# A change to a kernel

A Trainium2 kernel in raw Bass. Each change is traced through the code before it is run; then its result is given, and at the end why.

## The inputs

From the reference program:

~~~python
D_MODEL = 1024
BATCH = 1
SEQ = 512
DEPTH = 2
GRID_W = 64
CTX_LEN = 256
N_MIXERS = 2
BLK = 128
WINDOW = 128
ROPE_BASE = 10000.0
EPS = 1e-6
NEG_INF = -1e30
A_HEADS = 16
A_KV_HEADS = 4
A_GROUP = A_HEADS // A_KV_HEADS
A_HEAD_DIM = 64
A_WIDTH = A_HEADS * A_HEAD_DIM
A_KV_WIDTH = A_KV_HEADS * A_HEAD_DIM
A_IN = A_WIDTH + 2 * A_KV_WIDTH + A_WIDTH
B_HEADS = 16
B_NOPE = 64
B_ROPE = 32
B_V = 64
B_Q_RANK = 256
B_KV_RANK = 128
B_WIDTH = B_HEADS * B_V
B_IN = B_Q_RANK + B_KV_RANK + B_ROPE + B_WIDTH
CHUNK = 64
HEAD_DIM = 64
ROPE_THETA = 10000.0
A_Q_HEADS = (D_MODEL // 2) // HEAD_DIM
A_KV_HEADS_2 = A_Q_HEADS // 4
A_WINDOW = 128
A_PREV_CHUNKS = A_WINDOW // CHUNK
B_KEY_DIM = 128
B_VAL_DIM = 128
B_HEADS_2 = (D_MODEL // 2) // B_VAL_DIM
B_BLOCK = 32
C_HEADS = D_MODEL // HEAD_DIM
C_PREV_CHUNKS = 8
REL_CLIP = 128
D_FF = 2816
CONV_WIDTH = 3
A_Q_DIM = A_Q_HEADS * HEAD_DIM
A_KV_DIM = A_KV_HEADS_2 * HEAD_DIM
B_QK_DIM = B_HEADS_2 * B_KEY_DIM
ODD_IN = 3 * C_DIM
def setup_inputs(seed=0):
    out = dict(first_inputs(seed))
    for name, value in second_inputs(seed + 1).items():
        if name != "x":
            out[name + "_2"] = value
    return out
def setup_inputs(seed=0):
    import zlib
    import numpy as np
    out = dict(_drawn_inputs(seed))
    spreads = {}
    factors = {'norm_g_0': 4.621,
     'a_sinks_0': 8.0,
     'norm_g_1': 7.003,
     'b_q_norm_1': 8.0,
     'b_kv_norm_1': 4.59,
     'even_sinks_2': 8.0,
     'hgrn_norm_w_2': 3.477,
     'ffn_conv_b_2': 3.54}
    for name, (base, spread) in spreads.items():
        noise = np.random.default_rng([zlib.crc32(name.encode()), seed]).standard_normal(out[name].shape)
        drawn = base * np.exp(spread * noise) if base else spread * noise
        out[name] = __import__('jax').numpy.asarray(drawn.astype(out[name].dtype))
    for name, factor in factors.items():
        out[name] = (out[name] * factor).astype(out[name].dtype)
    return out
~~~

## The kernel

This version passes the check below. Parts that the changes do not touch are left out, as marked.

~~~python
from contextlib import ExitStack
import numpy as np
import concourse.bass as bass
from concourse import mybir
F32 = mybir.dt.float32
BF16 = mybir.dt.bfloat16
F32R = mybir.dt.float32r
U8 = mybir.dt.uint8
U32 = mybir.dt.uint32
ALU = mybir.AluOpType
ACT = mybir.ActivationFunctionType
AX_X = mybir.AxisListType.X
P = 128
D = 1024
KC = D // P
S = 512
C = 256
R = S + C
NT = S // P
# ... lines 20 to 41 left out
class Signal:
    def __init__(self, sem, name, values, final):
        self.sem, self.name, self.values, self.final, self.n = sem, name, values, final, 0
    def mark(self, *key):
        self.n += 1
        self.values[(self.name, key)] = self.n
        return self.sem, 1
    def __getitem__(self, key):
        key = key if isinstance(key, tuple) else (key,)
        if self.final:
            return self.sem, self.values[(self.name, key)]
        return self.sem, self.values.get((self.name, key), 1)
def build(nc, d, out, band_dram, values, final):
    ctx = ExitStack()
    with ctx:
        def sb(name, shape, dt=F32):
            return ctx.enter_context(nc.sbuf_tensor(name, shape, dt))
        def signal(name):
            return Signal(ctx.enter_context(nc.semaphore(name)), name, values, final)
        ps = ctx.enter_context(nc.psum_tensor("ps", [P, 8, 512], F32))
# ... lines 62 to 75 left out
        GB = over("GB", 0, 5120)
# ... lines 77 to 107 left out
        ctx.enter_context(nc.sbuf_tensor("regions", [P, max(overlays)], F32))
# ... lines 109 to 117 left out
        rotm = sb("rotm", [P, 2, P])
# ... lines 119 to 171 left out
        def rows(name, w, c0, n):
# ... lines 173 to 240 left out
        def ahead(act, key, more):
            upto = min(split_at[key] + more, len(split_keys) - 1)
            while split_done[0] <= upto:
                k = split_keys[split_done[0]]
                if split_done[0] >= SPLIT:
                    act.wait_ge(*grouped[values.get(("last use", split_keys[split_done[0] - SPLIT]), ())])
# ... lines 247 to 253 left out
        def claim(pe, b, *next_readers):
            for sgn, key in readers[b]:
                pe.wait_ge(*sgn[key])
            readers[b] = list(next_readers)
            return ps[:, b, :]
        def lin_bank(key):
            b = LIN[turn["lin"] % len(LIN)]
            turn["lin"] += 1
            values[("bank", key)] = b
            return b
# ... lines 264 to 268 left out
        def bank(key):
            return ps[:, values.get(("bank", key), 0), :]
# ... lines 271 to 281 left out
        def norm_square(act, st, k, src, rows):
            if k >= 2:
                act.wait_ge(*statted[st, k - 2])
            nc.scalar.activation(SQ[:, k % 2, 0:rows], src, ACT.Square).then_inc(*squared.mark(st, k))
# ... lines 286 to 303 left out
                nc.tensor.matmul(ps[:, values[("bank", "warm")], :], identb[:, :], maskb[:, :], start=True, stop=True)
# ... lines 305 to 314 left out
        def norm_spread(pe, st, nt, *next_readers):
            pe.wait_ge(*diag_made[st])
            for a, n in [(0, min(nt, 4))] + ([(4, nt - 4)] if nt > 4 else []):
                b = lin_bank(("rinv", st, a))
                claim(pe, b, *next_readers)
                for i in range(n):
                    ins = nc.tensor.matmul(ps[:, b, i * P:(i + 1) * P], STAT[:, 1, a + i:a + i + 1].to_broadcast([P, P]),
# ... lines 322 to 325 left out
        def score_span(A, r, i):
            tl = A["jobs"][r]["tiles"][i]
            n = 2 * (A["at"](r, i) % 2)
            return ps[:, n:n + 2, :].rearrange("p a b -> p (a b)")[:, tl["off"]:tl["off"] + tl["n"] * P]
        def att_scores(pe, A, r, i):
# ... lines 331 to 333 left out
            for b in (n, n + 1):
                claim(pe, b, (exp_made, (A["name"], r, i)))
# ... lines 336 to 341 left out
            for bk, ms in banks.items():
                for q, (c0, w, lhs, rhs) in enumerate(ms):
                    ins = nc.tensor.matmul(ps[:, bk, c0 % 512:c0 % 512 + w], lhs, rhs,
                                           start=(q == 0), stop=(q == len(ms) - 1), skip_group_check=True)
            ins.then_inc(*scores_made.mark(A["name"], r, i))
        def att_max(dve, A, r, i):
# ... lines 348 to 356 left out
            nc.vector.tensor_scalar(nb, MX[:, t % 4:t % 4 + 1], -A["scale"],
                                    NSINK[:, job["sink"]:job["sink"] + 1], ALU.mult, ALU.min)\
# ... lines 359 to 373 left out
        def att_rcp(dve, A, r):
# ... lines 375 to 377 left out
            if A["jobs"][r]["sink"] is not None:
                dve.wait_ge(*sink_made[A["name"], r])
                chain(dve, dve_step, nc.vector.tensor_tensor(SUM[:, a:a + 2, 0:nq], SUM[:, a:a + 2, 0:nq],
                                                             ESK[:, a:a + 2, 0:nq], ALU.add))
            nc.vector.reciprocal(RCP[:, a:a + 2, 0:nq], SUM[:, a:a + 2, 0:nq]).then_inc(*rcp_made.mark(A["name"], r))
        def att_spread(pe, A, r):
            key = ("bc", A["name"], r)
            b = t_bank(key)
            claim(pe, b, (bc_made, (A["name"], r)))
            pe.wait_ge(*rcp_made[A["name"], r])
            for i in range(A["jobs"][r]["nq"]):
                for h in (r - 1, r):
                    p0 = HD * (h % 2)
                    ins = nc.tensor.matmul(ps[p0:p0 + HD, b, i * P:(i + 1) * P],
# ... lines 392 to 394 left out
        def att_spread_keep(act, A, r):
# ... lines 396 to 399 left out
            nc.scalar.activation(A["bc"][:, 0:w], bank(("bc", A["name"], r))[:, 0:w], ACT.Copy)\
                .then_inc(*bc_made.mark(A["name"], r))
        def att_turn(pe, A, r, i):
            t = A["at"](r, i)
            pe.wait_ge(*exp_made[A["name"], r, i])
            for g, (first, blks, eng) in enumerate(A["jobs"][r]["tiles"][i]["lots"]):
                key = (A["name"], r, i, g)
                b = t_bank(("t",) + key)
                claim(pe, b, (pt_dve if eng == "dve" else pt_act, key))
                for q in range(len(blks)):
                    ins = nc.tensor.transpose(ps[:, b, q * P:(q + 1) * P],
                                              PB[:, t % 4, (first + q) * P:(first + q + 1) * P], ident[:, :])
                ins.then_inc(*turned.mark(*key))
        def att_keep(eng_name, A, r, i):
            for g, (first, blks, eng) in enumerate(A["jobs"][r]["tiles"][i]["lots"]):
# ... lines 415 to 423 left out
                src = bank(("t",) + key)[:, 0:len(blks) * P].rearrange("p (b q) -> p b q", q=P)
# ... lines 425 to 428 left out
        def att_pv(pe, A, r, q0, q1):
            n = len(A["jobs"][r]["pv"])
            if q0 == 0:
                claim(pe, 7, (o_made, (A["name"], A["jobs"][r]["pair"])))
# ... lines 433 to 436 left out
            for q in range(q0, q1):
                for h in (r - 1, r):
# ... lines 439 to 441 left out
                    ins = nc.tensor.matmul(ps[p0:p0 + HD, 7, a:z], v, PT[at][:, blk, q0_ + a:q0_ + z], start=(q == 0),
# ... lines 443 to 491 left out
        def att_pool(pool, A):
            for t in range(A["steps"]):
                if t in A["spread_at"]:
# ... lines 495 to 497 left out
                    nc.gpsimd.tensor_tensor(g, g, A["bc"][:, 0:g.shape[-1]], ALU.mult)\
# ... lines 499 to 570 left out
        def rope_products(dve, key, src, cos, sin, n, swap):
# ... lines 572 to 574 left out
            nc.vector.tensor_tensor(TMP[0:kp, 3, 0:n], src, cos, ALU.mult).then_inc(*dve_out.mark("cosed", *key))
            dve.wait_ge(*dve_out[("swapped",) + key])
            nc.vector.tensor_tensor(TMP[0:kp, 2, 0:n], TMP[0:kp, 2, 0:n], sin, ALU.mult)\
                .then_inc(*dve_out.mark("sinned", *key))
        def rope_sum(dve, key, dsts, n):
            dve.wait_ge(*dve_out[("sinned",) + key])
            for dst, p0, p1 in dsts:
                ins = nc.vector.tensor_tensor(dst, TMP[p0:p1, 2, 0:n], TMP[p0:p1, 3, 0:n], ALU.add)
# ... lines 583 to 607 left out
        e_i = part(15872, 2048).rearrange("p (t n) -> p t n", n=S)
# ... lines 609 to 623 left out
        def a_jobs():
            jobs = []
            for m in range(8):
                for seg in ("lat", "ctx"):
                    for hh in range(2):
# ... lines 629 to 632 left out
                        if seg == "lat":
                            for i in range(NT):
                                q = a_q2[m % 2][:, hh, i * P:(i + 1) * P]
                                lo, hi = max(i - 1, 0), min(i + 2, NT)
# ... lines 637 to 646 left out
                            pv += [(b, max(b - 1, 0) * P, min(b + 2, NT) * P, v(b)) for b in range(NT)]
# ... lines 648 to 661 left out
        def a_keep(dve, job, r):
# ... lines 663 to 666 left out
            chain(dve, dve_step, nc.vector.tensor_tensor(g, ps[:, 7, 0:nr], g, ALU.mult))
            two_parts(dve, a_oh[:, m, r0:r0 + nr], a_ol[:, m, r0:r0 + nr], g, ("A", (m, seg)))
        fill_at = {int(2.6 * f): f for f in range(len(fillers) + 1)}
        def a_fill_pe(pe, t):
# ... lines 671 to 673 left out
            if r and r % KC == 0:
                l, g, _ = fillers[r - KC]
                b = t_bank(("mods", l, g))
                claim(pe, b, (dve_out, ("mod", l, g)))
                pe.wait_ge(*dve_out["mrow", r - 1])
                for h in range(2):
                    ins = nc.tensor.matmul(ps[:, b, 8 * h:8 * h + 8], MROW[:, h * P:(h + 1) * P], sel8[:, :],
                                           start=True, stop=True)
                ins.then_inc(*grouped.mark("mods", l, g))
            if r < len(fillers):
                key = ("ada",) + fillers[r]
                b = t_bank(key)
                claim(pe, b, (dve_out, ("mrow", r)))
                landed_wait(pe, key)
                w, k = raw_slot(key), fillers[r][2]
                for j in range(4):
                    ins = nc.tensor.matmul(ps[32 * j:32 * j + 32, b, 0:256], SIL[:, k, :],
# ... lines 691 to 693 left out
        def a_fill_dve(dve, t):
# ... lines 695 to 697 left out
            if r and r % KC == 0:
                l, g, _ = fillers[r - KC]
                dve.wait_ge(*grouped["mods", l, g])
                src = bank(("mods", l, g))[:, 0:16].rearrange("p (h j s) -> p j h s", h=2, s=2)
                at = VCOL[f"ada_b_{l}"] + 8 * g
                for j in range(2):
                    ins = nc.vector.tensor_tensor(
                        MODS[:, l, 8 * g:8 * g + 8, j].rearrange("p (j h) -> p j h", h=2), src[:, :, :, j],
                        COL[:, at:at + 8].rearrange("p (j h) -> p j h", h=2), ALU.add)
                ins.then_inc(*dve_out.mark("mod", l, g))
            if r < len(fillers):
                key = ("ada",) + fillers[r]
                dve.wait_ge(*grouped[key])
                if fillers[r][2] == 0:
                    if r:
                        dve.wait_ge(*grouped["mods", *fillers[r - KC][:2]])
                    ins = nc.vector.tensor_copy(MROW[:, :], bank(key)[:, 0:256])
                else:
                    dve.wait_ge(*dve_out["mrow", r - 1])
                    ins = nc.vector.tensor_tensor(MROW[:, :], MROW[:, :], bank(key)[:, 0:256], ALU.add)
# ... lines 718 to 725 left out
        def b_jobs():
            jobs = []
            for m in range(16):
                p0 = HD * (m % 2)
                tiles = []
                for i in range(NT):
# ... lines 732 to 736 left out
                jobs.append({"nq": NT, "tiles": tiles, "pv": pv, "sink": None, "p0": p0, "pair": (m // 2, "lat")})
# ... lines 738 to 740 left out
        def b_keep(dve, job, r):
            g = b_gate(job)
            dve.wait_ge(*gated["B", r])
            nc.vector.tensor_tensor(g, ps[:, 7, :], g, ALU.mult).then_inc(*o_made.mark("B", job["pair"]))
        def b_prep_pe(pe, m, i):
            if i == 0:
                b = t_bank(("bq", m))
                claim(pe, b, (act_out, ("raw", "bq", m)))
                for k in range(2):
                    ins = nc.tensor.matmul(ps[0:96, b, :], b_uq[:, k, m * 96:(m + 1) * 96], b_cq[:, k, :],
                                           start=(k == 0), stop=(k == 1))
                ins.then_inc(*grouped.mark("bq", m))
            elif i < 3:
                a, n = ((0, S), (S, C))[i - 1]
                b = t_bank(("bk", m, a))
                claim(pe, b, (act_out, ("bk", m, a)))
                nc.tensor.matmul(ps[0:HD, b, 0:n], b_ukv[:, m * P:m * P + HD], b_ckv[:, a:a + n],
                                 start=True, stop=True).then_inc(*grouped.mark("bk", m, a))
        def b_prep_act(act, m, i):
            if i == 0:
# ... lines 761 to 763 left out
                nc.scalar.activation(b_raw[0:96, m % 2, :], bank(("bq", m))[0:96, :], ACT.Copy, scale=96 ** -0.5)\
                    .then_inc(*act_out.mark("raw", "bq", m))
            elif i < 3:
# ... lines 767 to 770 left out
                nc.scalar.activation(b_k[0:HD, m % 2, a:a + n], bank(("bk", m, a))[0:HD, 0:n], ACT.Copy)\
# ... lines 772 to 787 left out
        def e_jobs():
            jobs = []
            for m in range(4):
                for hh in range(2):
# ... lines 792 to 794 left out
                    for i in range(NT):
# ... lines 796 to 802 left out
                    for b in range(NT):
                        pv += [(b, b * P, (b + 1) * P, v(b))]
                        if b + 1 < NT:
                            pv += [(b, (b + 1) * P, (b + 2) * P, v(b))]
                    jobs.append({"nq": NT, "tiles": tiles, "pv": pv, "sink": 16 + 2 * m + hh, "p0": p0,
                                 "pair": (m, "lat")})
            return jobs
        def scaled_parts(dve, name, job, r, hi, lo):
            dve.wait_ge(*bc_made[name, r])
            chain(dve, dve_step, nc.vector.tensor_tensor(OT, ps[:, 7, :], BC, ALU.mult))
# ... lines 813 to 818 left out
        def o_jobs():
            jobs = []
            for m in range(16):
                p0 = HD * (m % 2)
                tiles = []
                for i in range(NT):
# ... lines 825 to 828 left out
                pv = [(b, b * P, S, o_v[:, b, m * HD:(m + 1) * HD]) for b in range(NT)]
                jobs.append({"nq": NT, "tiles": tiles, "pv": pv, "sink": None, "p0": p0, "pair": (m // 2, "lat")})
# ... lines 831 to 859 left out
        def o_wait(pe, r, i):
            if i == 0:
                pe.wait_ge(*pool_out["band low", r])
# ... lines 863 to 870 left out
        def sync_program(sp):
# ... lines 872 to 874 left out
            sp.wait_ge(consts_in, 16 * values.get("nconst", 1))
            for k in range(8):
                sp.dma_start(ada0(k), d["ada_w_0"][k * P:(k + 1) * P, 0:2 * D]).then_inc(ada_in[k // 2], 16)
            for n, (key, src, kc, w, _) in enumerate(panels):
                if n >= RAW:
# ... lines 880 to 882 left out
                    else:
                        sp.wait_ge(*grouped[values.get(("last use", last[0]), ())])
# ... lines 885 to 887 left out
            for t in range(NT):
                sp.dma_start(out[0, t * P:(t + 1) * P, :], OUTB[:, t * D:(t + 1) * D]).then_inc(stored, 16)
            sp.wait_ge(stored, 16 * NT)
        def gpsimd_program(pool):
# ... lines 892 to 901 left out
            nc.gpsimd.tensor_copy(ext[:, 0:384], ext[:, 384:385].to_broadcast([16, 384]))\
                .then_inc(*pool_out.mark("ext"))
            pool.wait_ge(*pool_out["ext"])
# ... lines 905 to 907 left out
            att_pool(pool, ATT_A)
            pool.wait_ge(*dve_out["roped", "aq", 7])
            pool.dma_start(ROPE[:, :, :], d["k_rope_b"]).then_inc(rope_in[1], 16)
            split_low(pool, ("a_o", 7))
            pool.wait_ge(*x_made["ao", 7, "ctx"])
            pool.dma_start(b_ukv, d["b_w_ukv_1"]).then_inc(heads_in, 16)
            pool.dma_start(b_uq, d["b_w_uq_1"].rearrange("(k p) n -> p k n", p=P)).then_inc(heads_in, 16)
            split_low(pool, ("b_g", 7))
            att_pool(pool, ATT_B)
            pool.wait_ge(*dve_out["roped", "bq", 15])
# ... lines 918 to 924 stand in the diff
            pool.wait_ge(*split_lo[("o_q", 7),])
            for m in range(16):
                if m >= 2:
                    pool.wait_ge(*scores_made["O", m - 2, 3])
                pool.dma_start(o_band[:, m % 2, :], band_row(m)).then_inc(band_in[m % 2], 16)
                pool.wait_ge(band_in[m % 2], 16 * (m // 2 + 1))
                nc.gpsimd.memset(o_band[64:P, m % 2, 448:512], NEG).then_inc(*pool_out.mark("band", m))
                pool.wait_ge(*pool_out["band", m])
                nc.gpsimd.tensor_copy(o_bh[:, m % 2, :], o_band[:, m % 2, :]).then_inc(*pool_out.mark("band high", m))
                pool.wait_ge(*pool_out["band high", m])
                nc.gpsimd.tensor_tensor(o_bl[:, m % 2, :], o_band[:, m % 2, :], o_bh[:, m % 2, :].bitcast(F32),
                                        ALU.subtract).then_inc(*pool_out.mark("band low", m))
                pool.wait_ge(*pool_out["band low", m])
# ... lines 938 to 949 left out
        def tensor_program(pe):
            pe.wait_ge(consts_in, 16 * values.get("nconst", 1))
            pe.wait_ge(*const_made["o3"])
            pe.wait_ge(*dve_out["vr_zero"])
            claim(pe, 7, (dve_out, ("cols",)))
            for t, vs in enumerate(VEC_TILES):
                k = sum(n for _, n in vs)
                ins = nc.tensor.transpose(ps[:, 7, t * P:t * P + k], VR[0:k, t, :], ident[0:k, 0:k])
            ins.then_inc(*vec_turned.mark(0))
            pe.wait_ge(rows_in, 16 * 6)
            for t in range(6):
                for hf in range(2):
                    b = lin_bank(("xt", t, hf))
                    claim(pe, b, (act_out if hf else dve_out, ("xt", t, hf)))
                    for c in range(4):
                        ins = nc.tensor.transpose(ps[:, b, c * P:(c + 1) * P],
# ... lines 966 to 969 left out
            claim(pe, lin_bank("ada0"), (act_out, ("mrow0",)))
            for k in range(8):
                if k % 2 == 0:
                    pe.wait_ge(ada_in[k // 2], 32)
                for g in range(4):
                    ins = nc.tensor.matmul(ps[32 * g:32 * g + 32, values[("bank", "ada0")], :], SIL[:, k, :],
# ... lines 976 to 981 left out
            claim(pe, 7, (dve_out, ("modcols",)))
            pe.wait_ge(*act_out["mrow0"])
            for c in range(4):
                ins = nc.tensor.matmul(ps[:, 7, 8 * c:8 * c + 8], mrow0[:, c * P:(c + 1) * P], sel8[:, :],
# ... lines 986 to 1003 left out
            for t in range(NT):
                for hf in range(2):
                    b = lin_bank(("out", t, hf))
                    claim(pe, b, (act_out if hf else dve_out, ("out", t)))
                    for c in range(4):
                        ins = nc.tensor.transpose(ps[:, b, c * P:(c + 1) * P],
# ... lines 1010 to 1018 left out
        def lin(pe, stage, key, m, h_, segs, *reader_of, ready=None, split=True):
# ... lines 1020 to 1025 left out
            for name, r0, nr in segs:
                gk = (stage, m, name)
                b = lin_bank(gk)
                claim(pe, b, *[f(m, name) for f in reader_of])
                if ready:
                    for k in range(8):
                        pe.wait_ge(*ready(k))
                        if split:
                            ins = split_product(ps[:, b, 0:nr], lambda k: (wh[:, k, :], wl[:, k, :]), h_(r0, nr), [k],
                                                k == 0, k == 7)
                        else:
                            ins = nc.tensor.matmul(ps[:, b, 0:nr], w[:, k, :], h_(r0, nr)(k), start=(k == 0), stop=(k == 7))
                elif split:
                    ins = split_product(ps[:, b, 0:nr], lambda k: (wh[:, k, :], wl[:, k, :]), h_(r0, nr), range(8))
                else:
                    for k in range(8):
                        ins = nc.tensor.matmul(ps[:, b, 0:nr], w[:, k, :], h_(r0, nr)(k), start=(k == 0), stop=(k == 7))
# ... lines 1043 to 1045 left out
        def lin_pair(pe, two, h_, segs, ready):
            outs = []
            for stage, key, m, reader_of in two:
                pe.wait_ge(*split_lo[key,])
                for name, r0, nr in segs:
                    b = lin_bank((stage, m, name))
                    claim(pe, b, reader_of(m, name))
                    outs.append((stage, key, m, name, r0, nr, b))
            for k in range(8):
                pe.wait_ge(*ready(k))
                for stage, key, m, name, r0, nr, b in outs:
                    wh, wl = parts_of(key)
                    ins = split_product(ps[:, b, 0:nr], lambda k: (wh[:, k, :], wl[:, k, :]), h_(r0, nr), [k],
# ... lines 1059 to 1063 left out
        def lin_rows(pe, stage, name, c, nn, tiles, reader):
            for t in tiles:
                claim(pe, lin_bank((stage, t)), reader(t))
            for hf in range(2):
# ... lines 1068 to 1070 left out
                for t in tiles:
                    b = values[("bank", (stage, t))]
                    hs = h_at(t * P, P)
                    ins = split_product(ps[:, b, 0:nn], lambda k: hs(4 * hf + k), lambda k: (wh[:, k, :], wl[:, k, :]),
# ... lines 1075 to 1100 left out
        def mixer_b_pe(pe):
# ... lines 1102 to 1118 left out
            for t in range(6):
                for hf in range(2):
                    b = lin_bank(("bv", t, hf))
                    claim(pe, b, (act_out if hf else dve_out, ("bv", t, hf)))
                    nc.tensor.matmul(ps[:, b, :], b_ckv[:, t * P:(t + 1) * P], wkv[:, hf * 8:hf * 8 + 8, HD:P],
# ... lines 1124 to 1138 left out
        def even_pe(pe):
# ... lines 1140 to 1149 left out
            for i in range(2):
                lin_rows(pe, f"ei{i}", "e_i", i, 256, range(4), lambda t: (act_out, (f"ei{i}", t)))
# ... lines 1152 to 1167 left out
        g_vb = GB[:, 0:1024].rearrange("p (b n) -> p b n", n=512)
        g_ke = GB[:, 1024:1536].rearrange("p (t n) -> p t n", n=P)
# ... lines 1170 to 1173 left out
        def hgrn_pe(pe):
            for n in range(4):
                b = lin_bank(("ket", n))
                claim(pe, b, (act_out, ("ket", n)))
                pe.wait_ge(*dve_out["ke", n])
                for t in range(NT):
                    ins = nc.tensor.transpose(ps[:, b, t * P:(t + 1) * P], e_f[:, n, t * P:(t + 1) * P], ident[:, :])
                ins.then_inc(*grouped.mark("ket", n))
                b = lin_bank(("gs", n))
                claim(pe, b, (dve_out, ("gs", n)))
                pe.wait_ge(*dve_out["kd", n])
                pe.wait_ge(*dve_out["qd", n])
                for t in range(NT):
                    ins = nc.tensor.matmul(ps[:, b, t * P:(t + 1) * P], e_kd[:, n, t * P:(t + 1) * P],
# ... lines 1188 to 1199 stand in the diff
                        norm_spread(pe, f"g{n - 1}", 4, (dve_out, ("hg_n", n - 1)))
                claim(pe, 7, (dve_out, ("go", n)))
                pe.wait_ge(*dve_out["gs", n])
                for t in range(NT):
                    nc.tensor.matmul(ps[:, 7, t * P:(t + 1) * P], e_i[:, t, n * P:(n + 1) * P], g_s[:, t, :],
                                     start=(t == 0), stop=False, skip_group_check=True)
                for t in range(NT):
                    pe.wait_ge(*dve_out["st", n, t])
                    for b4 in range(4):
                        b = 4 * t + b4
                        ins = nc.tensor.matmul(ps[:, 7, b * 32:(b + 1) * 32], g_st[:, b, :],
# ... lines 1211 to 1215 left out
        def ffn_pe(pe, l):
            before, after = ("s02", "s03") if l == 0 else ("s12", "s13")
            for what, i in ffn_order():
# ... lines 1219 to 1228 left out
                for m in range(8):
# ... lines 1230 to 1232 left out
                    b = lin_bank(gk)
                    claim(pe, b, (dve_out, ("part", l, i, m)))
                    for k in range(n):
# ... lines 1236 to 1238 left out
                        ins = split_product(ps[:, b, :], lambda k: (wh[:, k, :], wl[:, k, :]),
# ... lines 1240 to 1258 left out
        def copy_out(act, dst, key, done, func=ACT.Copy, scale=1.0, src=None):
            act.wait_ge(*grouped[key])
            nc.scalar.activation(dst, src if src is not None else bank(key)[:, 0:dst.shape[-1]], func, scale=scale)\
                .then_inc(*act_out.mark(*done))
        def scalar_program(act):
# ... lines 1264 to 1274 left out
            load(rotm[:, :, :], d["k_rot"])
# ... lines 1276 to 1281 left out
            values["nconst"] = nconst[0]
# ... lines 1283 to 1288 left out
            for t in range(6):
                act.wait_ge(*x_turned[t, 1])
                nc.scalar.activation(XC[:, 4:8, t * P:(t + 1) * P],
                                     bank(("xt", t, 1)).rearrange("p (c q) -> p c q", q=P), ACT.Copy)\
# ... lines 1293 to 1297 left out
            nc.scalar.activation(mrow0, bank("ada0"), ACT.Copy).then_inc(*act_out.mark("mrow0"))
# ... lines 1299 to 1302 left out
            for m in range(2):
                copy_out(act, raw[m % 2], ("ak", m, "lat"), ("raw", "ak", m))
                act.wait_ge(*grouped["ak", m, "ctx"])
                src = bank(("ak", m, "ctx"))
# ... lines 1307 to 1341 left out
            nc.scalar.activation(raw[0][96:P, :], bank(("kr", 0, "lat"))[96:P, :], ACT.Copy)\
                .then_inc(*act_out.mark("kr", "lat"))
            act.wait_ge(*grouped["kr", 0, "ctx"])
            for j in range(2):
                ins = nc.scalar.activation(b_k[64:96, j, S:R], bank(("kr", 0, "ctx"))[96:P, 0:C], ACT.Copy)
# ... lines 1347 to 1391 left out
            for i in range(2):
                ahead(act, ("e_i", i, 0), 2)
                for t in range(4):
                    copy_out(act, e_i[:, t, i * 256:(i + 1) * 256], (f"ei{i}", t), (f"ei{i}", t))
                ahead(act, ("e_i", i, 1), 3)
# ... lines 1397 to 1426 left out
            for t in range(NT):
                act.wait_ge(*x_turned["out", t, 1])
                nc.scalar.activation(OUTB[:, t * D + 512:(t + 1) * D], bank(("out", t, 1)), ACT.Copy)\
# ... lines 1430 to 1441 left out
        def high_parts(act, st, shift=None, l=None):
# ... lines 1443 to 1450 left out
        def hgrn_act_gates(act):
            for n in range(4):
                act.wait_ge(*dve_out["f", n])
                nc.scalar.activation(e_f[:, n, :], e_f[:, n, :], ACT.Ln).then_inc(*act_out.mark("lf", n))
            for n in range(4):
                act.wait_ge(*dve_out["lc", n])
                nc.scalar.activation(e_qb[:, n, :], e_cum[:, n, :], ACT.Exp).then_inc(*act_out.mark("ec", n))
                nc.scalar.activation(e_kd[:, n, :], e_cum[:, n, :], ACT.Exp, scale=-1.0).then_inc(*act_out.mark("enc", n))
                nc.scalar.activation(e_f[:, n, :], e_f[:, n, :], ACT.Exp).then_inc(*act_out.mark("elc", n))
        def hgrn_act(act):
            for n in range(4):
                act.wait_ge(*grouped["ket", n])
                if n >= 1:
                    act.wait_ge(*grouped["gd", n - 1, 3])
                nc.scalar.activation(g_ke[:, :, :], bank(("ket", n)).rearrange("p (t n) -> p t n", n=P), ACT.Copy)\
                    .then_inc(*act_out.mark("ket", n))
                if n:
                    hgrn_square(act, n - 1)
            hgrn_square(act, 3)
        def hgrn_square(act, n):
            norm_act(act, f"g{n}", 1, lambda k: g_o, lambda k: dve_out["go", n], S)
            norm_sqrt(act, f"g{n}", 1, 4)
        def ffn_act(act, l):
            after = "s03" if l == 0 else "s13"
            ahead(act, ("up_u", l, 0), 2)
            def gelu(m):
# ... lines 1477 to 1485 left out
            for what, i in ffn_order():
                if what == "up":
# ... lines 1488 to 1490 left out
                    nc.scalar.activation(f_u[:, i % 2, :], bank((f"u{l}", i, "lat")), ACT.Copy)\
# ... lines 1492 to 1502 left out
        def vector_program(dve):
# ... lines 1504 to 1507 left out
            for t, vs in enumerate(VEC_TILES):
                k = sum(n for _, n in vs)
                ins = nc.vector.tensor_copy(COL[:, t * P:t * P + k], ps[:, 7, t * P:t * P + k])
            ins.then_inc(*dve_out.mark("cols"))
            dve.wait_ge(*dve_out["cols"])
            dve.wait_ge(consts_in, 16 * values.get("nconst", 1))
            nc.vector.tensor_copy(identb[:, :], ident[:, :])
            nc.vector.tensor_copy(flip[:, :], rotm[:, 1, :]).then_inc(*dve_out.mark("flip"))
            nc.vector.tensor_copy(maskb[:, :], maskf).then_inc(*dve_out.mark("masks"))
            nc.vector.tensor_copy(hmask[:, :], HM[:, :]).then_inc(*dve_out.mark("hmask"))
            nc.vector.tensor_scalar(NSINK[:, :], SINK[:, :], -1.0, None, ALU.mult).then_inc(*dve_out.mark("nsink"))
# ... lines 1519 to 1523 left out
            for t in range(6):
                dve.wait_ge(*x_turned[t, 0])
                nc.vector.tensor_copy(XC[:, 0:4, t * P:(t + 1) * P],
                                      bank(("xt", t, 0)).rearrange("p (c q) -> p c q", q=P))\
# ... lines 1528 to 1530 left out
            src = ps[:, 7, 0:32].rearrange("p (c g j) -> p g c j", g=4, j=2)
            for j in range(2):
                ins = nc.vector.tensor_tensor(
                    MODS[:, 0, 0:16, j].rearrange("p (g c) -> p g c", c=4), src[:, :, :, j],
                    COL[:, VCOL["ada_b_0"]:VCOL["ada_b_0"] + 16].rearrange("p (g c) -> p g c", c=4), ALU.add)
# ... lines 1536 to 1554 left out
            nc.vector.tensor_tensor(TMP[96:P, 2, :], TMP[96:P, 2, :], ROPE[96:P, 1, :], ALU.mult)
            chain(dve, dve_step, nc.vector.tensor_tensor(TMP[96:P, 3, :], raw[0][96:P, :], ROPE[96:P, 0, :], ALU.mult))
            for j in range(2):
                ins = nc.vector.tensor_tensor(b_k[64:96, j, 0:S], TMP[96:P, 2, :], TMP[96:P, 3, :], ALU.add)
            ins.then_inc(*dve_out.mark("krs"))
            norm_recip(dve, "nkv", 6)
            for a, n in ((0, S), (S, C)):
                dve.wait_ge(*rinv_made["nkv", a // P])
                ins = nc.vector.scalar_tensor_tensor(b_ckv[:, a:a + n], b_ckv[:, a:a + n], col("b_kv_norm_1", 0),
                                                     bank(("rinv", "nkv", a // P))[:, 0:n], ALU.mult, ALU.mult)
# ... lines 1565 to 1568 left out
            for k in range(2):
                nc.vector.scalar_tensor_tensor(b_cq[:, k, :], b_cq[:, k, :], col("b_q_norm_1", k),
                                               bank(("rinv", "nq", 0)), ALU.mult, ALU.mult)\
                    .then_inc(*dve_out.mark("cqn", k))
            for t in range(6):
                dve.wait_ge(*grouped["bv", t, 0])
                nc.vector.tensor_copy(b_v[:, t, 0:512], bank(("bv", t, 0))).then_inc(*dve_out.mark("bv", t, 0))
# ... lines 1576 to 1581 left out
            for k in range(8):
                nc.vector.scalar_tensor_tensor(XC[:, k, 0:S], XC[:, k, 0:S], col("final_g", k),
                                               bank(("rinv", "nf", 0)), ALU.mult, ALU.mult)\
# ... lines 1585 to 1592 left out
            for i in range(4):
                for t in range(4):
                    dve.wait_ge(*grouped[f"ov{i}", t])
                    nc.vector.tensor_copy(o_v[:, t, i * 256:(i + 1) * 256], bank((f"ov{i}", t))[:, 0:256])\
# ... lines 1597 to 1605 left out
            for t in range(NT):
                dve.wait_ge(*x_turned["out", t, 0])
                nc.vector.tensor_copy(OUTB[:, t * D:t * D + 512], bank(("out", t, 0))).then_inc(*dve_out.mark("out", t))
        def residual(dve, st, segs, l):
            for m in range(8):
                for j, (s, r0, nr) in enumerate(segs):
                    dve.wait_ge(*grouped[st, m, s])
                    nc.vector.scalar_tensor_tensor(XC[:, m, r0:r0 + nr], bank((st, m, s))[:, 0:nr],
                                                   MODS[:, l, 16 + m, j:j + 1], XC[:, m, r0:r0 + nr], ALU.mult, ALU.add)\
                        .then_inc(*(x_made.mark(st, m, s) if len(segs) == 2 else x_made.mark(st, m)))
        def gains(dve, l):
            chain(dve, dve_step, nc.vector.tensor_scalar(GS[:, :, :], MODS[:, l, 8:16, :], 1.0, None, ALU.add))
            for j in range(2):
                ins = nc.vector.tensor_tensor(GS[:, :, j], GS[:, :, j],
                                              COL[:, VCOL[f"norm_g_{l}"]:VCOL[f"norm_g_{l}"] + 8], ALU.mult)
            ins.then_inc(*dve_out.mark("modb", l))
            dve.wait_ge(*dve_out["modb", l])
        def normed_parts(dve, st, l=None, w=None):
            dve.wait_ge(*rinv_made[st, 0 if l is None else 4])
            segs = LAT if l is None else BOTH
            for k in range(9):
                if k < 8:
                    if k >= 2:
                        dve.wait_ge(*h_made[st, k - 2])
                    for j, (s, r0, nr) in enumerate(segs):
                        gain = col("norm_w_2", 8 * w + k) if l is None else GS[:, k, j:j + 1]
                        ins = nc.vector.scalar_tensor_tensor(SQ[:, k % 2, r0:r0 + nr], XC[:, k, r0:r0 + nr], gain,
                                                             bank(("rinv", st, 4 * j))[:, 0:nr], ALU.mult, ALU.mult)
                    ins.then_inc(*dve_out.mark("scaled", st, k))
                if k >= 1:
                    q = k - 1
                    dve.wait_ge(*act_out["hh", st, q])
                    for j, (s, r0, nr) in enumerate(segs):
# ... lines 1639 to 1641 left out
                        else:
                            ins = nc.vector.scalar_tensor_tensor(lo, t, MODS[:, l, q, j:j + 1], hi.bitcast(F32),
                                                                 ALU.add, ALU.subtract)
                    ins.then_inc(*h_made.mark(st, q))
        def keep_y(dve, st, key):
            for m in range(8):
                dve.wait_ge(*grouped[key(m)])
                nc.vector.tensor_copy(y_of[st][:, m, :], bank(key(m))).then_inc(*dve_out.mark("y", st, m))
        def add_y(dve, st, w):
            dve.wait_ge(*rinv_made[st, 0])
            for k in range(9):
                if k < 8:
                    nc.vector.scalar_tensor_tensor(y_of[st][:, k, :], y_of[st][:, k, :], col("norm_w_2", 8 * w + k),
                                                   bank(("rinv", st, 0)), ALU.mult, ALU.mult)\
                        .then_inc(*dve_out.mark("ynormed", st, k))
                if k >= 1:
                    dve.wait_ge(*dve_out["ynormed", st, k - 1])
                    nc.vector.tensor_tensor(XC[:, k - 1, 0:S], XC[:, k - 1, 0:S], y_of[st][:, k - 1, :], ALU.add)\
# ... lines 1660 to 1665 left out
        def even_dve(dve):
# ... lines 1667 to 1672 left out
            chain(dve, dve_step, nc.vector.tensor_tensor(LB[:, 0, :], LB[:, 1, :], LB[:, 2, :], ALU.add))
            chain(dve, dve_step, nc.vector.reciprocal(LB[:, 3, :], LB[:, 0, :]))
            chain(dve, dve_step, nc.vector.tensor_tensor(LB[:, 4, :], LB[:, 1, :], LB[:, 3, :], ALU.mult))
            chain(dve, dve_step, nc.vector.tensor_scalar(LB[:, 5, :], LB[:, 4, :], -1.0, 1.0, ALU.mult, ALU.add))
            for n in range(4):
                dve.wait_ge(*act_out["ef", n])
                nc.vector.tensor_scalar(e_f[:, n, :], e_f[:, n, :], LB[:, 5, n:n + 1], LB[:, 4, n:n + 1],
                                        ALU.mult, ALU.add).then_inc(*dve_out.mark("f0", n))
                dve.wait_ge(*dve_out["f0", n])
                nc.vector.tensor_scalar(e_kk[:, n, :], e_f[:, n, :], -1.0, 1.0, ALU.mult, ALU.add)\
                    .then_inc(*dve_out.mark("f", n))
            for n in range(4):
                dve.wait_ge(*act_out["lf", n])
                nc.vector.tensor_tensor_scan(e_cum[:, n, :], scan_mask[:, :], e_f[:, n, :], 0.0, ALU.mult, ALU.add)\
# ... lines 1687 to 1692 left out
            for n in range(4):
# ... lines 1694 to 1697 left out
                nc.vector.tensor_tensor(e_qb[:, n, :], bank(("eqb", n, "lat")), e_qb[:, n, :], ALU.mult)\
                    .then_inc(*dve_out.mark("qd", n))
                dve.wait_ge(*act_out["elc", n])
                nc.vector.tensor_tensor(e_kd[:, n, :], e_kd[:, n, :], e_kk[:, n, :], ALU.mult)\
                    .then_inc(*dve_out.mark("kd", n))
                nc.vector.tensor_tensor(e_f[:, n, :], e_f[:, n, :], e_kk[:, n, :], ALU.mult)\
# ... lines 1704 to 1708 left out
        def hgrn_dve(dve):
# ... lines 1710 to 1712 left out
            for n in range(4):
                for t in range(NT):
                    if t == 0:
# ... lines 1716 to 1718 left out
                        for tt in range(NT):
                            ins = nc.vector.copy_predicated(g_s[:, tt, :], hmask[:, :],
                                                            bank(("gs", n))[:, tt * P:(tt + 1) * P])
                        ins.then_inc(*dve_out.mark("gs", n))
                        chain(dve, dve_step, nc.vector.memset(g_st[:, 0, :], 0.0))
                    if t >= 1:
                        states(dve, n, t - 1)
                    if n and t == 1:
                        norm_recip(dve, f"g{n - 1}", 4)
                    if n and t == 2:
                        hgrn_gated(dve, n - 1)
                states(dve, n, 3)
                dve.wait_ge(*grouped["go", n])
# ... lines 1732 to 1747 stand in the diff
                                           ALU.mult, ALU.mult).then_inc(*dve_out.mark("hg_n", n))
            dve.wait_ge(*dve_out["hg_n", n])
            chain(dve, dve_step, nc.vector.tensor_tensor(g_rec, g_rec, e_gb[:, n, :], ALU.mult))
            two_parts(dve, e_oh[1][:, n, :], e_ol[1][:, n, :], g_rec, ("hg", n))
        def states(dve, n, t):
            dve.wait_ge(*grouped["gd", n, t])
            for b4 in range(4):
                b = 4 * t + b4
                if b == 15:
                    ins.then_inc(*dve_out.mark("st", n, t))
# ... lines 1758 to 1764 stand in the diff
                elif b != 14:
                    chain(dve, dve_step, ins)
        def ffn_dve(dve, l):
            cw, cb = f"conv_w{l}", "ffn_conv_b_2"
            y = y_of["s03" if l == 0 else "s13"]
            def conv(m):
                u, c = f_u[:, m % 2, :], f_c[:, m % 2, :]
                dve.wait_ge(*act_out["u", l, m])
                if m >= 2:
                    dve.wait_ge(*act_out["gelu", l, m - 2])
                chain(dve, dve_step, nc.vector.tensor_scalar(c, u, col(cw, 44 + m), col(cb, 22 * l + m),
                                                             ALU.mult, ALU.add))
                chain(dve, dve_step, nc.vector.scalar_tensor_tensor(c[:, 1:S], u[:, 0:S - 1], col(cw, 22 + m),
                                                                    c[:, 1:S], ALU.mult, ALU.add))
                nc.vector.scalar_tensor_tensor(c[:, 2:S], u[:, 0:S - 2], col(cw, m), c[:, 2:S],
                                               ALU.mult, ALU.add).then_inc(*dve_out.mark("conv", l, m))
            def gate(m):
                dve.wait_ge(*act_out["gelu", l, m])
                dve.wait_ge(*grouped[f"v{l}", m, "lat"])
                nc.vector.tensor_tensor(f_e[:, m % 2, :], bank((f"v{l}", m, "lat")), f_e[:, m % 2, :],
                                        ALU.mult).then_inc(*dve_out.mark("prod", l, m))
# ... lines 1786 to 1789 left out
            for what, i in ffn_order():
# ... lines 1791 to 1795 left out
                for m in range(8):
                    dve.wait_ge(*grouped[f"down{l}", i, m])
                    src = bank((f"down{l}", i, m))
                    if i == 0:
                        ins = nc.vector.tensor_copy(y[:, m, :], src)
                    else:
                        dve.wait_ge(*dve_out["part", l, i - 1, m])
                        ins = nc.vector.tensor_tensor(y[:, m, :], src, y[:, m, :], ALU.add)
# ... lines 1804 to 1882 left out
def program(nc, arrays, values, final):
# ... lines 1884 to 1886 left out
    build(nc, d, out, band, values, final)
def kernel(**inputs):
# ... lines 1889 to 1891 left out
    values = {}
    for final in (False, True):
        nc = bacc.Bacc("TRN2", target_bir_lowering=False, num_devices=1)
        program(nc, arrays, values, final)
    r = run(nc, [{f"in_{n}": v for n, v in arrays.items()}], core_ids=[0])
    return r.results[0]["out_0"]
~~~

## The check

Each version is built for the chip and then run in the instruction-level simulator with its race detector on. The run must end, and the outputs must be finite and agree with the reference within bounds. A version can fail by a data race, a semaphore race, a deadlock, NaN or inf, wrong values, a read of memory that it has not written, or a refusal by the build. The simulator fills memory that was never written with NaN and refuses most reads of bytes that still belong to an earlier tile.

## Change 1, to the kernel above

~~~diff
--- before.py
+++ after.py
@@ -918,7 +918,6 @@
             pool.dma_start(ROPE[:, :, :], d["k_rope_e"]).then_inc(rope_in[2], 16)
             split_low(pool, ("e_gb", 3))
             pool.wait_ge(*o_made["E", (3, "lat")])
-            hgrn_values(pool)
             split_low(pool, ("down", 0, 2, 7))
             pool.wait_ge(ext_in, 32)
             split_low(pool, ("o_q", 7))
@@ -1188,12 +1187,18 @@
                                            e_qb[:, n, t * P:(t + 1) * P], start=True, stop=True)
                 ins.then_inc(*grouped.mark("gs", n))
                 pe.wait_ge(*act_out["ket", n])
+                if n == 0:
+                    for i in range(2):
+                        pe.wait_ge(*act_out[f"ei{i}", 3])
+                for q in range(4):
+                    claim(pe, lin_bank(("gd", n, q)), (dve_out, ("st", n, 3)))
                 for t in range(NT):
-                    b = lin_bank(("gd", n, t))
-                    claim(pe, b, (dve_out, ("st", n, t)))
-                    pe.wait_ge(*pool_out["vb", n, t])
-                    nc.tensor.matmul(ps[:, b, :], g_ke[:, t, :], g_vb[:, t % 2, :], start=True, stop=True)\
-                        .then_inc(*grouped.mark("gd", n, t))
+                    for q in range(4):
+                        rows = slice(32 * q, 32 * q + 32)
+                        ins = nc.tensor.matmul(ps[:, values[("bank", ("gd", n, q))], t * P:(t + 1) * P], g_ke[rows, t, :],
+                                               e_i[rows, t, n * P:(n + 1) * P], start=True, stop=True,
+                                               tile_position=(32 * q, 0))
+                    ins.then_inc(*grouped.mark("gd", n, t))
                     if n and t == 1:
                         norm_stats(pe, f"g{n - 1}", 1, 4, 2)
                     if n and t == 2:
@@ -1732,16 +1737,6 @@
                 nc.vector.tensor_copy(g_o, ps[:, 7, :]).then_inc(*dve_out.mark("go", n))
             norm_recip(dve, "g3", 4)
             hgrn_gated(dve, 3)
-        def hgrn_values(pool):
-            for n in range(4):
-                for t in range(NT):
-                    pool.wait_ge(*act_out[f"ei{n // 2}", t])
-                    if n or t >= 2:
-                        pool.wait_ge(*(grouped["gd", n, t - 2] if t >= 2 else grouped["gd", n - 1, t + 2]))
-                    for b in range(4):
-                        ins = nc.gpsimd.tensor_scalar(g_vb[:, t % 2, b * P:(b + 1) * P], e_i[:, t, n * P:(n + 1) * P],
-                                                      rotm[:, 0, b:b + 1], None, ALU.mult)
-                    ins.then_inc(*pool_out.mark("vb", n, t))
         def hgrn_gated(dve, n):
             dve.wait_ge(*rinv_made[f"g{n}", 0])
             nc.vector.scalar_tensor_tensor(g_rec, g_o, col("hgrn_norm_w_2", n), bank(("rinv", f"g{n}", 0)),
@@ -1758,7 +1753,7 @@
                     dve.wait_ge(*dve_out["st", n, t])
                     return
                 ins = nc.vector.scalar_tensor_tensor(g_st[:, b + 1, :], g_st[:, b, :], blk_decay[:, n, b:b + 1],
-                                                     bank(("gd", n, t))[:, b4 * P:(b4 + 1) * P], ALU.mult, ALU.add)
+                                                     bank(("gd", n, b4))[:, t * P:(t + 1) * P], ALU.mult, ALU.add)
                 if b4 == 3:
                     ins.then_inc(*dve_out.mark("st", n, t))
                     dve.wait_ge(*dve_out["st", n, t])
~~~

### Trace

1. The hunks, in order.
 - `gpsimd_program` loses `hgrn_values(pool)`, the producer of `g_vb` and of the `vb` marks on `pool_out`.
 - `hgrn_pe` gains two waits at n == 0. It claims four banks `("gd", n, q)` up front with reader `("st", n, 3)`. For each t it issues four matmuls on 32-row slices of `g_ke` and `e_i`, into columns `t*P:(t+1)*P` of bank q.
 - The `hgrn_values` definition goes.
 - `states` reads `bank(("gd", n, b4))[:, t*P:(t+1)*P]` in place of `bank(("gd", n, t))[:, b4*P:...]`.

2. Does the arithmetic survive? Before, block b used all 128 rows with values scaled by `rotm[:, 0, b:b + 1]`, so the product held only rows the indicator kept. Now K = 32 rows `32*q .. 32*q+31` are contracted directly. That matches if the indicator marks 32-row blocks, which `b*32` in the `go` matmul and `blk_decay[:, n, b]` suggest; the fill of `rotm` is left out. For n=0, t=1, b4=2, block b=6 is read from bank q=2, columns 128:256. PE wrote exactly that with rows 64:96 of tile 1. The indices agree, and b=14 reads q=2, columns 384:512.

3. Are the operands legal? The row slices start at 0, 32, 64 and 96 and the tile positions are (32q, 0), equal to the operands' start partitions. The output starts at partition 0, spans 128 partitions and is 128 fp32 columns wide inside one 2 KiB bank. `g_ke` is a part of GB, and `e_i` is a part of ARENA. Every matmul has `start=True, stop=True`. A later start in the bank clears only written bits, not data, and no open accumulation exists there. Finished columns of earlier t stay intact.

4. Do two row tiles meet in one bank? At one t, q = 0..3 write four different claimed banks, provided LIN has at least four entries. Between t and t+1, q=3 of t goes to bank 3 and q=0 of t+1 to bank 0; q is tied to its bank, so every row tile keeps its own.

5. Who orders `e_i` before its read? The removed Pool code waited on `act_out["ei{n//2}", t]`. PE now waits at n=0 on `("ei0", 3)` and `("ei1", 3)`. The scalar program marks t = 0..3 in order on a strict FIFO queue with a counting semaphore, so both halves are complete. `g_ke` is still covered by `pe.wait_ge(*act_out["ket", n])`, and its overwrite by `act.wait_ge(*grouped["gd", n - 1, 3])`. The gd increment sits on the q=3 matmul. MATMULs complete in program order, so it covers q = 0..2.

6. Can the held banks deadlock? `claim(pe, lin_bank(("gd", n, q)), (dve_out, ("st", n, 3)))` keeps four banks until the end of `states(dve, n, 3)`. At t == 1 and t == 2 PE calls `norm_stats` and `norm_spread`, which take further banks. With seven LIN banks the order is ket 0, gs 1, gd 2-5, spread 6, which does not land on a gd bank. With six, spread takes the ket bank, free by then. With four, spread would wait for `st n 3` before `gd n 3` is issued. The LIN definition and `norm_stats` body are left out, so nothing printed establishes a cycle.

7. Is the reader mark sufficient for reuse? In `states`, at b == 15 the increment attaches to the b=14 instruction, the last DVE read of the gd banks. Bank q=3 was last read at t=2, b4=3, followed by a wait on `("st", n, 2)`. Reuse at n+1 is covered.

8. Does the removed Pool work carry other ordering? Its waits held Pool back before `split_low(pool, ("down", 0, 2, 7))`. Those splits now may start sooner, but they follow ACT's high parts, and `ahead` waits for the last use of a split slot. The body of `split_low` is left out. The visible `g_vb` readers and `vb` waits are all gone. The local name `rows` shadows a function that the printed part of `hgrn_pe` does not call.

9. What orders a DVE read of bank q against PE's next writes into it? Formerly each t had its own bank. Now, for n=0, PE issues t=0 (columns 0:128 of banks 0..3) and increments `gd 0 0`, then t=1 (columns 128:256) with no wait between. DVE passes `dve.wait_ge(*grouped["gd", n, t])` for t=0 and reads columns 0:128 of the same banks. Bytes are disjoint, but the bank and all four quadrants are shared. The Trainium skill's PSUM page states that a TensorE write and a VectorE read in one bank × quadrant collide even at disjoint columns, and that the hardware does not arbitrate.

10. Does some other wait order the pair? At n=1 PE issues t=2, then `norm_spread` waits on `diag_made["g0"]`, which depends on `norm_recip`. DVE calls that after `states(dve, 1, 0)`. This orders the t=0 reads before PE's t=3 writes. After it DVE goes straight to `states(dve, 1, 1)`, reading columns 128:256 of banks 0..3, while PE finishes the spread and writes columns 384:512. No `st` wait stands before them; the first is in the `go` loop, after all gd matmuls. The suspicion of step 9 stays open, and at n ≥ 1 the timing places both engines near each other.

11. Weighing. Values, operand legality, bank reuse and `e_i` ordering close. The LIN count leaves a lesser chance of a stall. The fault met first is the unordered PE write beside a DVE read in one gd bank, created by putting four t blocks into each bank. Forecast: a PSUM bank conflict reported as a data race; a pass remains possible if only overlapping bytes are compared.

Verdict before the run: it fails with a data race (chance of passing: 36 in 100).

### Result

The version failed with a data race.

~~~text
PsumBankConflict: PSUM bank conflict (core 0): DVE READ(ps) and the earlier PE WRITE(ps) both use PSUM bank 6, partitions 0-31, and nothing orders them: the earlier instruction is PE instruction #4946 and engine DVE is only synchronized with PE instructions through #4937.
Prior Instruction I-6858 :  PE Matmult out=[dt.float32@ps_set+3456:[[4096, 128], [1, 128]]] in=[dt.float32@ARENA_set+17408:[[18688, 32], [1, 128]], dt.float32@GB_set+1408:[[5120, 32], [1, 128]]] start_tensor_calc=True stop_tensor_calc=True tile_size=(32, 128) tile_position=(0, 0) 
Current Instruction I-18930 : DVE TensorScalarPtr wait:S[grouped]>=214 out=[dt.float32@GB_set+1664:[[5120, 128], [1, 128]]] in=[dt.float32@GB_set+1536:[[5120, 128], [1, 128]], dt.float32@blk_decay_set:[[64, 128], [1, 1]], dt.float32@ps_set+3072:[[4096, 128], [1, 128]]] op0=AluOpType.mult reverse0=False op1=AluOpType.add reverse1=False apply_transpose=False is_tensor_scalar_addr=False is_scalar_tensor_tensor=True is_tensor_tensor_scan=False negate_second_output=False  update:S[dve_step]++1
~~~

## Trying a fix

Step 9 found this. Bank 6 is `("gd", 0, 0)`: DVE reads its t = 0 columns after wait 214, which covers PE through #4937; PE #4946 writes its t = 3 columns. PE must wait for `("st", n, t - 1)` before the matmuls of t.

~~~diff
--- before.py
+++ after.py
@@ -1194,4 +1194,6 @@
                     claim(pe, lin_bank(("gd", n, q)), (dve_out, ("st", n, 3)))
                 for t in range(NT):
+                    if t:
+                        pe.wait_ge(*dve_out["st", n, t - 1])
                     for q in range(4):
                         rows = slice(32 * q, 32 * q + 32)
~~~

The `gd` wait orders each read after PE's writes of its t, and the new wait orders the next writes after the last read. No printed cycle arises: `norm_stats` follows `gd n 1`, `norm_recip` needs only that, and `norm_spread` precedes PE's wait for `("st", n, 2)`. The left-out LIN count and the Pool splits, which now start earlier, could still hide a second fault; a pass is more likely. Chance of passing: 78 in 100.

The patched version passed the check.

The run confirms that the `st` wait closes the fault; it was not run on a chip. The patch cures it and gives up PE's gd writes for t + 1 overlapping DVE's reads for t. "PE must wait" is too strong: holding DVE's reads behind the bank's last write would also order them. With the calls left in place, though, that would close a cycle at n >= 1 if the left-out body of `norm_recip` marks `diag_made`: `norm_spread` waits for that before `gd n 3`, and DVE calls `norm_recip` after `states(dve, n, 0)`. "`norm_recip` needs only that" guesses at a left-out body, as does "which now start earlier" about the splits.

## Why change 1 failed

Before the change each t had its own bank, so `("gd", n, t)` covered the only matmul into it, and the claim on `("st", n, t)` held back the next. The Trainium skill's PSUM page gives the rule: a TensorE write and a VectorE read in one bank × quadrant collide even at disjoint columns, unarbitrated. A chip would be harmed whenever the two overlap in time: error status and mostly wrong read data (not run).

The trace in hindsight. The forecast was right. Step 9 decided it: disjoint bytes, shared bank and quadrants, no wait between successive t. Step 10 moved to n = 1, where a left-out body matters; n = 0 has no such wait and needed no timing argument. The bank numbers in steps 4, 9 and 10 only label q. Step 6 rested on the left-out LIN list and `norm_stats` body, and step 8 partly on `split_low`. The failing run does not settle the step 6 stall; the patched version holds the same four banks and ran to its end.

To carry over. When a change regroups matmul outputs so that one PSUM bank collects several loop trips, check that each read from another engine is ordered against every write into that bank that shares a 32-partition quadrant with it: after the last one, or with the next write waiting for the read. Waiting for the columns that it reads is not enough.
